# A change to a kernel

A Trainium2 kernel in raw Bass. Each change is traced through the code before it is run; then its result is given, and at the end why.

## The inputs

From the reference program:

~~~python
D_MODEL = 1024
BATCH = 1
SEQ = 256
DEPTH = 2
DEC_BATCH = 8
DEC_SEQ = 4
PAST_LEN = 2048
PAGE_SIZE = 128
N_MIXERS = 2
N_A_LAYERS = (DEPTH + 1) // 2
N_B_LAYERS = DEPTH // 2
MIX_WIDTH = D_MODEL // 2
N_MEM = 256
N_XHEADS = 4
XHEAD_DIM = (D_MODEL // 2) // N_XHEADS
XATTN_WIDTH = N_XHEADS * XHEAD_DIM
CONV_A_WIDTH = 31
CONV_B_WIDTH = 3
N_EXPERTS = 64
TOP_K = 8
N_GROUPS = 8
TOPK_GROUPS = 4
EXPERT_FF = D_MODEL // 4
SHARED_FF = EXPERT_FF
ROUTED_SCALE = 2.5
EXPERT_BLOCK = 128
LN_EPS = 1e-5
DEEPNORM_ALPHA = (2 * DEPTH) ** 0.25
DEEPNORM_BETA = (8 * DEPTH) ** -0.25
kernel_name = "interleaved_conv_memxattn_moe_step"
_drawn_inputs = setup_inputs
def setup_inputs(seed: int = 0) -> dict:
    key = jax.random.key(seed)
    ks = iter(jax.random.split(key, 40))
    def nrm(shape, scale):
        return jax.random.normal(next(ks), shape, jnp.float32) * scale
    d, c, f, e = D_MODEL, MIX_WIDTH, EXPERT_FF, N_EXPERTS
    beta = DEEPNORM_BETA
    win_a = 2 * c + XATTN_WIDTH
    win_b = 3 * c + XATTN_WIDTH
    w_kv = jnp.concatenate([nrm((DEPTH, d, XATTN_WIDTH), d ** -0.5),
                            nrm((DEPTH, d, XATTN_WIDTH), d ** -0.5 * beta)], axis=-1)
    return {
        "x_prompt": nrm((BATCH, SEQ, d), 1.0),
        "x_sample": nrm((DEC_BATCH, DEC_SEQ, d), 1.0),
        "mem_prompt": nrm((BATCH, N_MEM, d), 1.0),
        "cache_mem_k": nrm((DEPTH, DEC_BATCH, N_MEM, N_XHEADS, XHEAD_DIM), 1.0),
        "cache_mem_v": nrm((DEPTH, DEC_BATCH, N_MEM, N_XHEADS, XHEAD_DIM), beta),
        "state_conv_a": nrm((N_A_LAYERS, DEC_BATCH, CONV_A_WIDTH - 1, c), 0.5),
        "state_conv_b": nrm((N_B_LAYERS, DEC_BATCH, CONV_B_WIDTH - 1, c), 0.5),
        "w_in_a": nrm((N_A_LAYERS, d, win_a), d ** -0.5),
        "conv_a_w": nrm((N_A_LAYERS, CONV_A_WIDTH, c), CONV_A_WIDTH ** -0.5),
        "conv_a_b": nrm((N_A_LAYERS, c), 0.02),
        "norm_a_g": 1.0 + nrm((N_A_LAYERS, c), 0.02),
        "norm_a_b": nrm((N_A_LAYERS, c), 0.02),
        "w_in_b": nrm((N_B_LAYERS, d, win_b), d ** -0.5),
        "conv_b_w": nrm((N_B_LAYERS, CONV_B_WIDTH, c), CONV_B_WIDTH ** -0.5),
        "w_kv": w_kv,
        "w_out": nrm((DEPTH, c + XATTN_WIDTH, d), (c + XATTN_WIDTH) ** -0.5 * beta),
        "ln1_g": 1.0 + nrm((DEPTH, d), 0.02),
        "ln1_b": nrm((DEPTH, d), 0.02),
        "w_router": nrm((DEPTH, d, e), d ** -0.5),
        "router_bias": nrm((DEPTH, e), 0.01),
        "w_gate": nrm((DEPTH, e, d, f), d ** -0.5),
        "w_up": nrm((DEPTH, e, d, f), d ** -0.5),
        "w_down": nrm((DEPTH, e, f, d), f ** -0.5 * beta),
        "ws_gate": nrm((DEPTH, d, SHARED_FF), d ** -0.5),
        "ws_up": nrm((DEPTH, d, SHARED_FF), d ** -0.5),
        "ws_down": nrm((DEPTH, SHARED_FF, d), SHARED_FF ** -0.5 * beta),
        "ln2_g": 1.0 + nrm((DEPTH, d), 0.02),
        "ln2_b": nrm((DEPTH, d), 0.02),
    }
def setup_inputs(seed=0):
    import zlib
    import numpy as np
    out = dict(_drawn_inputs(seed))
    spreads = {}
    factors = {'norm_a_b': 2.751}
    for name, (base, spread) in spreads.items():
        noise = np.random.default_rng([zlib.crc32(name.encode()), seed]).standard_normal(out[name].shape)
        drawn = base * np.exp(spread * noise) if base else spread * noise
        out[name] = __import__('jax').numpy.asarray(drawn.astype(out[name].dtype))
    for name, factor in factors.items():
        out[name] = (out[name] * factor).astype(out[name].dtype)
    return out
~~~

## The kernel

This version passes the check below. Parts that the changes do not touch are left out, as marked.

~~~python
from contextlib import ExitStack
import concourse.bass as bass
from concourse import mybir
F32 = mybir.dt.float32
F32R = mybir.dt.float32r
BF16 = mybir.dt.bfloat16
I32 = mybir.dt.int32
ALU = mybir.AluOpType
ACT = mybir.ActivationFunctionType
AX = mybir.AxisListType
P = 128
D = 1024
C = D // P
SEQ, NB, NS = 256, 8, 4
TOK = SEQ + NB * NS
ROWS = [P, P, NB * NS]
START = [0, P, 2 * P]
T = len(ROWS)
CH = 512
CC = CH // P
H, HD, MEM = 4, 128, 256
DEPTH = 2
ALPHA = (2 * DEPTH) ** 0.25
# ... lines 24 to 26 left out
E, FF = 64, 256
GROUPS, TOP_GROUPS, ROUTED = 8, 4, 2.5
PAIRS = E // 2
WIN = 64
PASSES = -(-TOK // WIN)
NPARAM = [34, 3]
BIG = 1e30
# ... lines 34 to 39 stand in the diff
    memory += [(("kv", n, m), "act") for n in range(2) for m in range(2)]
    memory += [(("kT", hp), "act") for hp in range(2)]
    jobs = [(("xT", t, hf), "act" if hf == 0 else "dve") for t in range(T) for hf in range(2)]
    small = [(("params",), "act")] + [(("hist", q), "dve") for q in range(2 if layer == 0 else 1)]
    if layer == 0:
        jobs += [(("g", m), "act") for m in range(4)] + small + [(("a", m), "dve") for m in range(4)]
    else:
        jobs = memory + jobs + [(("c", m), "act") for m in range(4)] + small
        jobs += [(("h", m), "dve") for m in range(4)] + [(("b", m), "act") for m in range(4)]
    jobs += [(("q", m), "act") for m in range(4)]
    if layer == 0:
        jobs += memory
    jobs += [(("newp",), "act"), (("news",), "act")]
    jobs += [(("sc", hp, t), "act") for hp in range(2) for t in range(2)]
    jobs += [(("KT", b, hp), "act") for b in range(NB) for hp in range(2)]
    jobs += [(("scs",), "act")]
    jobs += [(("PT", h), "act") for h in range(H)]
# ... lines 57 to 67 stand in the diff
    table, count, turn = {}, {"pe": 0, "act": 0, "dve": 0}, 0
    for layer in range(DEPTH):
        holder = {}
        for name, drainer in job_list(layer):
            if name == ("scs",):
                bank = BANKS
            else:
                bank, turn = turn % BANKS, turn + 1
# ... lines 76 to 80 left out
JOBS = number_jobs()
def build_program(nc, I, O):
    with ExitStack() as ctx:
        sem = lambda name: ctx.enter_context(nc.semaphore(name))
        sb = lambda name, shape, dt=F32: ctx.enter_context(nc.sbuf_tensor(name, shape, dt))
        ring = sb("ring", [P, SLOTS, 4096])
        x = sb("x", [P, T, D])
        y = sb("y", [P, T, D])
        xT = sb("xT", [P, C, TOK])
        lnp = sb("lnp", [P, 2, D])
        ident = sb("ident", [P, P])
# ... lines 92 to 97 stand in the diff
        tokid = sb("tokid", [P, T])
        thresholds = sb("thresholds", [1, PASSES - 1])
        passes = sb("passes", [1, DEPTH], I32)
        passes_f = sb("passes_f", [1, 8])
        bn = sb("bn", [P, T, 2, 6])
# ... lines 103 to 111 left out
        mb = lambda name, shape, dt=F32: mix.enter_context(nc.sbuf_tensor(name, shape, dt))
# ... lines 113 to 115 left out
        catT = mb("catT", [P, C, TOK])
# ... lines 117 to 124 left out
        qT = mb("qT", [P, H, TOK])
        wr = mb("wr", [P, C, E])
# ... lines 127 to 135 left out
        xb = sb("xb", [P, 2, 3, C, P], BF16)
        xb2 = sb("xb2", [P, C, P], BF16)
        xb2m = sb("xb2m", [P, C, P], BF16)
        slots = sb("slots", [P, PAIRS + 1, 12])
        score = sb("score", [P, T, E])
# ... lines 141 to 159 left out
        mem_loaded = [sem(f"mem_loaded{layer}") for layer in range(DEPTH)]
        small_loaded = [sem(f"small_loaded{layer}") for layer in range(DEPTH)]
        router_loaded = [sem(f"router_loaded{layer}") for layer in range(DEPTH)]
# ... lines 163 to 167 left out
        filled = sem("filled")
        drained = {"act": sem("drained_act"), "dve": sem("drained_dve")}
        dve_seq = sem("dve_seq")
# ... lines 171 to 176 left out
        var_ready = sem("var_ready")
        rstd_ready = sem("rstd_ready")
        ln_done = sem("ln_done")
        conv_ready = sem("conv_ready")
        mix_ready = sem("mix_ready")
        part0_ready = sem("part0_ready")
# ... lines 183 to 205 left out
        added = sem("added")
        more_sems = [{n: sem(f"more_{n}{layer}") for n in (
            "landed", "slotm", "cols", "sel", "gathered", "xs", "slotv", "slots", "gate", "up", "silu", "h", "hT",
            "hTc", "down", "yh", "yl", "combined", "added", "shift")} for layer in range(DEPTH)]
# ... lines 210 to 215 stand in the diff
            eng.wait_ge(filled, JOBS[(layer, *name)][1])
        def wait_drained(eng, layer, *name):
            _, _, drainer, n, _ = JOBS[(layer, *name)]
            eng.wait_ge(drained[drainer], n)
        uses = [0] * SLOTS
        landing = {}
        def tile_plan():
            for layer in range(DEPTH):
# ... lines 224 to 231 left out
        def tile_at(layer, n):
            return ring[:, (FIRST_TILE[layer] + n) % SLOTS, :]
        def wait_tile(eng, layer, n):
            g = FIRST_TILE[layer] + n
            eng.wait_ge(landed[g % SLOTS], landing[g])
        IN_PARTS = [["g", "a", "q"], ["c", "h", "b", "q"]]
        tiles = []
        for layer in range(DEPTH):
            ins = [(("in", i), (part, 3)) for i, part in enumerate(IN_PARTS[layer])]
# ... lines 241 to 248 stand in the diff
            return tiles[layer][n][1]
        def wait_tile_used(eng, g):
            if g < 0:
                return
            layer = int(g >= FIRST_TILE[1])
            n = g - FIRST_TILE[layer]
            if n < MIX_TILES[layer]:
                wait_filled(eng, layer, *last_job(layer, n))
            else:
                pair, part = divmod(n - MIX_TILES[layer], 3)
                eng.wait_ge(tile_used, 2 * (PAIRS * layer + pair) + (2 if part == 2 else 1))
# ... lines 260 to 262 left out
        for layer in range(DEPTH):
# ... lines 264 to 270 left out
        def _(sp):
            sp.dma_start(x[:, 0:2, :], I["x_prompt"][0].rearrange("(t p) d -> p t d", p=P)).then_inc(x_loaded, 16)
            sp.dma_start(x[0:ROWS[2], 2, :], I["x_sample"].rearrange("b s d -> (b s) d")).then_inc(x_loaded, 16)
            def load_tile(layer, n):
                g = FIRST_TILE[layer] + n
                dst = ring[:, g % SLOTS, :]
                wait_tile_used(sp, g - SLOTS)
# ... lines 278 to 302 left out
            for layer in range(DEPTH):
                more = more_sems[layer]
                for n in range(MIX_TILES[layer]):
                    load_tile(layer, n)
                    if n == (2 if layer == 0 else 1):
                        if layer == 1:
                            sp.wait_ge(gathered, PAIRS + 1)
# ... lines 310 to 317 left out
                for b in range(2):
                    for c in range(3):
                        wait_tile_used(sp, g0 + 3 * b + c - SLOTS)
                        load_pair(b, b, c)
                with sp.Fori(1, PAIRS // 2) as j:
                    for b in range(2):
                        for c in range(3):
                            sp.wait_ge(tile_used, 2 * PAIRS * layer + 4 * j + 2 * b - 4 + (2 if c == 2 else 1))
                            load_pair(2 * j + b, b, c)
                sp.wait_ge(passes_ready, layer + 1)
                npass = sp.value_load(passes[0:1, layer:layer + 1], min_val=1, max_val=PASSES)
                with sp.If(npass > 1):
                    sp.wait_ge(added, 6 * PAIRS * (layer + 1))
                    with sp.Fori(1, npass) as p:
                        with sp.Fori(0, PAIRS) as k:
                            sp.wait_ge(more["added"], 6 * PAIRS * (p - 1) + 6 * k + 1)
                            for c in range(3):
                                sp.dma_start(ring[:, c, :].rearrange("p (e n) -> p e n", e=2),
                                             experts[layer][c][bass.ds(2 * k, 2)].rearrange("e p n -> p e n")
# ... lines 337 to 343 stand in the diff
            sp.wait_ge(y_stored, 48)
            sp.wait_ge(stored, 16 * 4 * DEPTH)
            sp.wait_ge(hist_stored, 16)
        @block.gpsimd
        def _(pool):
# ... lines 349 to 369 left out
            pool.affine_select(out=valid[:, 2:3], in_=valid[:, 2:3], compare_op=ALU.is_gt, fill=0.0,
                               base=ROWS[2], pattern=[[0, 1]], channel_multiplier=-1).then_inc(consts_ready, 1)
            load_norm(0)
            pool.dma_start(O[6][0, :, 0:26, :], I["state_conv_a"][0, :, 4:30, :]).then_inc(hist_stored, 16)
            for layer in range(DEPTH):
# ... lines 375 to 387 left out
                pool.wait_ge(ln_done, T * (2 * layer + 1))
                load_norm(2 * layer + 1)
                if layer + 1 < DEPTH:
                    pool.wait_ge(ln_done, T * (2 * layer + 2))
                    load_norm(2 * layer + 2)
        @block.scalar
# ... lines 394 to 401 stand in the diff
                wait_filled(act, layer, *name)
                return psum_of(layer, *name)
            def load_small(layer):
                if layer == 0:
# ... lines 406 to 416 left out
                act.dma_start(wr[:, :, :], I["w_router"][layer].rearrange("(p c) e -> p c e", c=C)
                               ).then_inc(router_loaded[layer], 16)
                act.dma_start(rb[:, :], I["router_bias"][layer:layer + 1, :].to_broadcast([P, E])
                               ).then_inc(router_loaded[layer], 16)
            load_small(0)
            act.wait_ge(consts_ready, 1)
            for layer in range(DEPTH):
                more = more_sems[layer]
                done = drained["act"]
                def drain_memT():
                    for m in range(2):
                        for hf in range(2):
                            b = drain(layer, "memT", m, hf)
                            copy(memT[:, 4 * hf:4 * hf + 4, P * m:P * m + P], b.rearrange("p (c r) -> p c r", c=4)
                                 ).then_inc(done, 1)
                def drain_kv():
                    wait_filled(act, layer, "memT", 1, 1)
                    for n in range(2):
                        for m in range(2):
                            b = drain(layer, "kv", n, m)
                            copy(kv[:, m, 512 * n:512 * n + 512], b).then_inc(done, 1)
                    for hp in range(2):
                        b = drain(layer, "kT", hp)
                        copy(kT[:, 2 * hp:2 * hp + 2, :], b.rearrange("p (h q) -> p h q", h=2)).then_inc(done, 1)
                if layer == 1:
                    drain_memT()
                    norm_std(1)
                    act.wait_ge(ln_done, 6 * layer)
# ... lines 445 to 447 left out
                for t in range(T):
                    b = drain(layer, "xT", t, 0)
                    r = ROWS[t]
                    copy(xT[:, 0:4, START[t]:START[t] + r], b[:, 0:4 * r].rearrange("p (c r) -> p c r", c=4)).then_inc(done, 1)
                for m in range(4):
                    b = drain(layer, "g" if layer == 0 else "c", m)
# ... lines 454 to 457 left out
                if layer == 1:
                    for m in range(4):
                        b = drain(layer, "b", m)
                        copy(ct[:, m, :], b[:, 0:TOK]).then_inc(done, 1)
                for m in range(4):
                    b = drain(layer, "q", m)
                    copy(qT[:, m, :], b[:, 0:TOK]).then_inc(done, 1)
# ... lines 465 to 468 left out
                b = drain(layer, "newp")
                copy(y[0:np_, 2, 0:CH], b[0:np_, :]).then_inc(done, 1)
                b = drain(layer, "news")
                copy(y[0:ns_, 2, CH:2 * CH], b[0:ns_, :]).then_inc(done, 1)
                for j, (hp, t) in enumerate([(hp, t) for hp in range(2) for t in range(2)]):
# ... lines 474 to 479 left out
                    ins.then_inc(done, 1)
                for s in range(NB):
                    for hp in range(2):
                        b = drain(layer, "KT", s, hp)
                        copy(KT[s % 2][:, 2 * hp:2 * hp + 2, :], b.rearrange("p (h q) -> p h q", h=2)
                             ).then_inc(done, 1)
                act.wait_ge(max_ready, 5 * layer + 5)
                act.activation(Ps[:, :], ps[:, BANKS, 0:MEM], ACT.Exp, bias=mx[:, 8:9], scale=SCALE,
                               accum_out=sums[:, 8:9]).then_inc(done, 1)
                for h in range(H):
                    b = drain(layer, "PT", h)
                    copy(PT[:, h, :, :], b.rearrange("p (m q) -> p m q", m=2)).then_inc(done, 1)
                for h in range(H):
                    b = drain(layer, "o", h)
                    copy(catT[:, CC + h, 0:SEQ], b[:, 0:SEQ]).then_inc(done, 1)
                b = drain(layer, "PTs")
# ... lines 496 to 499 left out
                copy(spread[:, :, 36 * (NB - 1):MEM], bv[:, :, NB - 1, :]).then_inc(done, 1)
                b = drain(layer, "os")
                copy(PTs[:, 0, :], b[:, 0:P]).then_inc(done, 1)
                b = drain(layer, "osT")
                copy(catT[:, CC:C, SEQ:TOK], b[:, 0:P].rearrange("p (h q) -> p h q", h=H)).then_inc(done, 1)
                if layer == 0:
                    b = drain(layer, "var")
                    act.activation(sig[:, 1, :], b[:, 0:TOK], ACT.Sqrt, bias=eps[:, :], scale=1.0 / CH).then_inc(done, 1)
                if layer == 0:
                    for cc in range(CC):
                        act.wait_ge(conv_ready, cc + 1)
                        act.activation(catT[:, cc, :], ct[:, cc, :], ACT.Silu, bias=pcol[:, cc, 33:34],
# ... lines 512 to 526 stand in the diff
                    if t < 2:
                        copy(xb[:, t, 1, :, :], rest).then_inc(part1_ready, 1)
                    else:
                        copy(xb2[32:64, :, :], rest)
                        copy(xb2m[0:32, :, :], rest).then_inc(part1_ready, 1)
                for f in range(2):
                    b = drain(layer, "sgate", f)
                    act.activation(sig[:, f, :], b[:, 0:TOK], ACT.Silu).then_inc(done, 1)
# ... lines 535 to 538 left out
                def round_y(k):
                    act.wait_ge(tile_used, 2 * PAIRS * layer + 2 * k + 2)
                    copy(yh[:, :], ps[:, DOWN:DOWN + 2, :].rearrange("p b n -> p (b n)")).then_inc(yh_done, 1)
                def step(k, b):
# ... lines 543 to 546 left out
                    copy(hT[:, :, :], ps[:, SMALL, 0:FF].rearrange("p (f s) -> p f s", f=2)).then_inc(hT_copied, 1)
# ... lines 548 to 575 left out
        def _(dve):
            links = [0]
            def link(ins):
                links[0] += 1
                ins.then_inc(dve_seq, 1)
                dve.wait_ge(dve_seq, links[0])
            done = drained["dve"]
            def drain(layer, *name):
                wait_filled(dve, layer, *name)
                return psum_of(layer, *name)
# ... lines 586 to 590 left out
            def conv_taps(layer, cc, j0, j1):
                w, pw, sw = conv_parts(layer)
                for j in range(j0, j1):
                    for part in range(2):
                        if part == 0:
                            out = catT[:, cc, 0:SEQ]
                            src = cb[:, cc, j:j + SEQ]
                        else:
                            out = catT[:, cc, SEQ:TOK].rearrange("p (b s) -> p b s", b=NB)
                            src = cb[:, cc, pw:pw + NB * sw].rearrange("p (b s) -> p b s", b=NB)[:, :, j:j + NS]
                        if j == 0 and layer == 0:
                            ins = dve.tensor_scalar(out, src, pcol[:, cc, 0:1], pcol[:, cc, 31:32], ALU.mult, ALU.add)
                        elif j == 0:
                            ins = dve.tensor_scalar(out, src, pcol[:, cc, 0:1], None, ALU.mult)
                        else:
                            dve.wait_ge(dve_seq, links[0] - 1)
# ... lines 607 to 621 stand in the diff
                                              ALU.subtract, ALU.mult))
                dve.scalar_tensor_tensor(x[0:r, t, :], x[0:r, t, :], rstd[0:r, t:t + 1], lnp[0:r, 1, :],
                                         ALU.mult, ALU.add).then_inc(ln_done, 1)
            dve.wait_ge(consts_ready, 1)
            for layer in range(DEPTH):
                more = more_sems[layer]
                w, pw, sw = conv_parts(layer)
                for t in range(T):
                    b = drain(layer, "xT", t, 1)
                    r = ROWS[t]
                    dve.tensor_copy(xT[:, 4:8, START[t]:START[t] + r],
                                    b[:, 0:4 * r].rearrange("p (c r) -> p c r", c=4)).then_inc(done, 1)
# ... lines 634 to 636 left out
                for q in range(2 if layer == 0 else 1):
                    b = drain(layer, "hist", q)
# ... lines 639 to 643 left out
                    ins.then_inc(done, 1)
# ... lines 645 to 649 left out
                for m in range(CC):
                    b = drain(layer, "a" if layer == 0 else "h", m)
                    wait_drained(dve, layer, "g" if layer == 0 else "c", m)
                    dve.tensor_tensor(cb[:, m, w - 1:pw], b[:, 0:SEQ], sig[:, m, 0:SEQ], ALU.mult)
                    dve.tensor_tensor(samples[:, m, :, w - 1:sw], b[:, SEQ:TOK].rearrange("p (b s) -> p b s", b=NB),
                                      sig[:, m, SEQ:TOK].rearrange("p (b s) -> p b s", b=NB), ALU.mult
                                      ).then_inc(done, 1)
# ... lines 657 to 670 left out
                def soft_max(j):
                    b = drain(layer, "sc", *order[j])
# ... lines 673 to 683 left out
                def soft_norm_samples():
                    wait_drained(dve, layer, "scs")
                    link(dve.reciprocal(sums[:, 8:9], sums[:, 8:9]))
                    dve.tensor_scalar(Ps[:, :], Ps[:, :], sums[:, 8:9], None, ALU.mult).then_inc(prob_ready, 1)
# ... lines 688 to 693 left out
                drain(layer, "scs")
                link(dve.tensor_reduce(mx[:, 8:9], ps[:, BANKS, 0:MEM], AX.X, ALU.max))
                dve.tensor_scalar(mx[:, 8:9], mx[:, 8:9], -SCALE, None, ALU.mult).then_inc(max_ready, 1)
# ... lines 697 to 702 left out
                if links[0]:
                    dve.wait_ge(dve_seq, links[0])
                dve.memset(spread, 0.0).then_inc(spread_cleared, 1)
                if layer == 0:
                    b = drain(layer, "mean")
# ... lines 708 to 710 left out
                    ins.then_inc(done, 1)
                    wait_drained(dve, layer, "mean")
                    for cc in range(CC):
                        ins = dve.tensor_tensor(catT[:, cc, :], ct[:, cc, :], ct[:, cc, :], ALU.mult)
                    ins.then_inc(centred, 1)
                    wait_drained(dve, layer, "var")
                    link(dve.reciprocal(sig[:, 0, :], sig[:, 1, :]))
                    for cc in range(CC):
                        dve.tensor_tensor(ct[:, cc, :], ct[:, cc, :], sig[:, 0, :], ALU.mult).then_inc(conv_ready, 1)
                else:
# ... lines 721 to 738 stand in the diff
                                    b[:, 0:4 * r].rearrange("p (c r) -> p c r", c=4)).then_inc(done, 1)
                if layer == 0:
                    dve.wait_ge(stored, 16 * 4)
                else:
                    dve.wait_ge(stored, 16 * 8)
                dve.memset(slots[:, :, :], -1.0)
                dve.memset(score[32:64, 2, :], 0.0)
                dve.memset(score[64:128, 2, :], 0.0)
                link(dve.memset(grp[:, :, 8:12], -BIG))
                wait_drained(dve, layer, "logits", T - 1)
                dve.wait_ge(router_loaded[layer], 32)
                rbb = rb[:, :].unsqueeze(1).to_broadcast([P, T, E])
                link(dve.tensor_tensor(cand[:, :, :], score[:, :, :], rbb, ALU.add))
                for t in range(T):
                    for g in range(GROUPS):
                        ins = dve.max(top[:, t, g, :], cand[:, t, 8 * g:8 * g + 8])
                link(ins)
                link(dve.tensor_tensor(grp[:, :, 0:8], top[:, :, 0:8, 0], top[:, :, 0:8, 1], ALU.add))
                for t in range(T):
                    ins = dve.max(top[:, t, 8, :], grp[:, t, 0:8])
                link(ins)
                link(dve.memset(top[:, :, 8, TOP_GROUPS:8], -BIG))
# ... lines 761 to 791 left out
                def rest_after(t):
                    r = ROWS[t]
                    dve.wait_ge(part0_ready, T * layer + t + 1)
                    part0 = xb[:, t, 0, :, :] if t < 2 else xb2[0:r, :, :]
# ... lines 796 to 798 left out
                def part2_of(t):
                    r = ROWS[t]
                    dve.wait_ge(part1_ready, T * layer + t + 1)
                    part1, part2 = (xb[:, t, 1, :, :], xb[:, t, 2, :, :]) if t < 2 else (xb2m[0:r, :, :], xb2[64:96, :, :])
# ... lines 803 to 805 left out
                    rest_after(t)
                for t in range(T):
                    part2_of(t)
                for f in range(2):
# ... lines 810 to 821 stand in the diff
                    dve.scalar_tensor_tensor(cand[0:r, t, :], b[0:r, 0:E], 1.0, mask[0:r, t, :], ALU.add, ALU.mult
                                             ).then_inc(done, 1)
                wait_drained(dve, layer, "rank", T - 1)
                for t in range(T):
                    r = ROWS[t]
                    dve.tensor_scalar(sl[0:r, :, t, 2:4], cand[0:r, t, :].rearrange("p (k h) -> p k h", h=2),
                                      -1.0, None, ALU.add)
                b = drain(layer, "count")
                dve.tensor_reduce(passes_f[:, 0:1], b[0:1, 0:E], AX.X, ALU.max).then_inc(done, 1)
# ... lines 831 to 913 left out
                with dve.If(npass > 1):
# ... lines 915 to 917 left out
                    with dve.Fori(1, npass) as p:
                        dve.wait_ge(more["shift"], p)
                        dve.tensor_scalar(window[:, :], window[:, :], float(WIN), None,
                                          ALU.add).then_inc(more["shift"], 1)
                        with dve.Fori(0, PAIRS) as k:
# ... lines 923 to 932 left out
                            low_y().then_inc(more["yl"], 1)
                            for m in range(6):
                                dve.wait_ge(more["combined"], 6 * n + m + 1)
                                add_back(m).then_inc(more["added"], 1)
# ... lines 937 to 943 stand in the diff
        @block.tensor
        def _(pe):
            def start(layer, *name):
                bank, _, _, _, before = JOBS[(layer, *name)]
                if before is not None:
                    wait_drained(pe, *before)
                return ps[:, bank, :]
            def turn(out, in_, r, c):
                return pe.transpose(out, in_, ident[0:r, 0:r])
            pe.wait_ge(consts_ready, 1)
            pe.wait_ge(x_loaded, 32)
            for layer in range(DEPTH):
# ... lines 956 to 972 stand in the diff
                        mv_ = kv[:, m, :].rearrange("p (j c) -> p c j", c=C)
                        for hf in range(2):
                            b = start(layer, "memT", m, hf)
                            for c in range(4):
                                ins = turn(b[:, P * c:P * c + P], mv_[:, 4 * hf + c, :], P, P)
                            ins.then_inc(filled, 1)
                    wait_drained(pe, layer, "memT", 1, 1)
                    for n in range(2):
                        tn = tile_no(layer, "kv", n)
                        wait_tile(pe, layer, tn)
                        wt = tile_at(layer, tn).rearrange("p (c n) -> p c n", c=C)
                        for m in range(2):
# ... lines 985 to 987 left out
                            ins.then_inc(filled, 1)
                    wait_drained(pe, layer, "kv", 0, 1)
                    for hp in range(2):
# ... lines 991 to 995 left out
                        ins.then_inc(filled, 1)
                def turn_small():
# ... lines 998 to 1000 left out
                    for cc in range(CC):
                        ins = turn(b[:, n * cc:n * cc + n], prow[0:n, P * cc:P * cc + P], n, P)
                    ins.then_inc(filled, 1)
                    for q in range(2 if layer == 0 else 1):
                        b = start(layer, "hist", q)
                        n = (4 if layer == 0 else 8) * (w - 1)
                        for cc in range(CC):
                            ins = turn(b[:, n * cc:n * cc + n], y[0:n, 2, CH * q + P * cc:CH * q + P * cc + P], n, P)
                        ins.then_inc(filled, 1)
# ... lines 1010 to 1016 stand in the diff
                    wait_tile(pe, layer, tile_no(layer, "in", n))
                    wt = tile_at(layer, tile_no(layer, "in", n)).rearrange("p (c n) -> p c n", c=C)
                    for m in range(4):
                        b = start(layer, part, m)
                        for c in range(C):
                            ins = pe.matmul(b[:, 0:TOK], wt[:, c, P * m:P * m + P], xT[:, c, :], start=c == 0, stop=c == C - 1)
                        ins.then_inc(filled, 1)
# ... lines 1024 to 1032 left out
                ins.then_inc(filled, 1)
# ... lines 1034 to 1038 left out
                ins.then_inc(filled, 1)
                wait_drained(pe, layer, "kT", 1)
                wait_drained(pe, layer, "q", 3)
                for hp in range(2):
                    for t in range(2):
# ... lines 1044 to 1048 left out
                        ins.then_inc(filled, 1)
# ... lines 1050 to 1055 left out
                for s in range(NB):
                    if s % 4 == 0:
                        tn = tile_no(layer, "K", s // 4)
                        wait_tile(pe, layer, tn)
                        kt = tile_at(layer, tn).rearrange("p (b m n) -> p b m n", b=4, m=2)
                    for hp in range(2):
# ... lines 1062 to 1067 left out
                        ins.then_inc(filled, 1)
# ... lines 1069 to 1071 left out
                ins.then_inc(filled, 1)
                for h in range(H):
# ... lines 1074 to 1078 left out
                    ins.then_inc(filled, 1)
                wait_drained(pe, layer, "kv", 1, 1)
                for h in range(H):
# ... lines 1082 to 1086 left out
                    ins.then_inc(filled, 1)
# ... lines 1088 to 1091 left out
                ins.then_inc(filled, 1)
                wait_drained(pe, layer, "PTs")
                b = start(layer, "os")
                for s in range(NB):
                    tn = tile_no(layer, "V", s // 4)
                    if s % 4 == 0:
                        wait_tile(pe, layer, tn)
# ... lines 1099 to 1104 left out
                ins.then_inc(filled, 1)
                wait_drained(pe, layer, "os")
                b = start(layer, "osT")
                turn(b[:, 0:P], PTs[:, 0, :], P, P).then_inc(filled, 1)
                if layer == 0:
                    pe.wait_ge(dve_seq, conv_end[0])
                    b = start(layer, "mean")
                    for cc in range(CC):
                        ins = pe.matmul(b[:, 0:TOK], ones[:, :], catT[:, cc, :], start=cc == 0, stop=cc == CC - 1)
                    ins.then_inc(filled, 1)
                    pe.wait_ge(centred, 1)
                    b = start(layer, "var")
                    for cc in range(CC):
                        ins = pe.matmul(b[:, 0:TOK], ones[:, :], catT[:, cc, :], start=cc == 0, stop=cc == CC - 1)
# ... lines 1119 to 1147 stand in the diff
                    wt = tile_at(layer, tn)[:, 2048 * i:2048 * i + 2048].rearrange("p (c j f) -> p c f j", c=C, f=2)
                    for f in range(2):
                        b = start(layer, part, f)
                        for c in range(C):
                            ins = pe.matmul(b[:, 0:TOK], wt[:, c, f, :], xT[:, c, :], start=c == 0, stop=c == C - 1)
                        ins.then_inc(filled, 1)
                tn = tile_no(layer, "sd")
# ... lines 1155 to 1166 stand in the diff
                for t in range(T):
                    r = ROWS[t]
                    b = start(layer, "rank", t)
                    for u in range(t):
                        pe.matmul(b[0:r, 0:E], ones[:, 0:r], mask[:, u, :], start=u == 0, stop=False)
                    pe.matmul(b[0:r, 0:E], tri[0:r, 0:r], mask[0:r, t, :], start=t == 0, stop=True).then_inc(filled, 1)
                b = start(layer, "count")
                for t in range(T):
                    ins = pe.matmul(b[:, 0:E], ones[:, :], mask[:, t, :], start=t == 0, stop=t == T - 1)
                ins.then_inc(filled, 1)
# ... lines 1177 to 1193 left out
                def hidden_mm(slot, b, c0, c1):
                    wt = ring[:, slot:slot + 2, :].rearrange("p u (e c f) -> p e c u f", e=2, c=C)
# ... lines 1196 to 1205 left out
                def down_mm(slot):
                    wt = ring[:, slot, :].rearrange("p (e f n) -> p e f n", e=2, f=2)
# ... lines 1208 to 1304 left out
    arrays, ins = {}, {}
# ... lines 1306 to 1308 left out
        ins[name] = nc.dram_tensor(f"in_{name}", a.shape, mybir.dt.from_np(a.dtype), kind="ExternalInput").ap()
# ... lines 1310 to 1313 left out
~~~

## The check

Each version is built for the chip and then run in the instruction-level simulator with its race detector on. The run must end, and the outputs must be finite and agree with the reference within bounds. A version can fail by a data race, a semaphore race, a deadlock, NaN or inf, wrong values, a read of memory that it has not written, or a refusal by the build. The simulator fills memory that was never written with NaN and refuses most reads of bytes that still belong to an earlier tile.

## Change 1, to the kernel above

~~~diff
--- before.py
+++ after.py
@@ -34,6 +34,8 @@
 SLOTS = 6
 MIX_TILES = [13, 14]
 FIRST_TILE = [0, MIX_TILES[0] + 3 * PAIRS]
+NORM_ORDER = [[2, 0, 1], [0, 1, 2]]
+NORM1_GROUPS = [[2, 0], [1]]
 BANKS = 7
 def job_list(layer):
     memory = [(("memT", m, hf), "act") for m in range(2) for hf in range(2)]
@@ -57,11 +59,12 @@
     jobs += [(("o", h), "act") for h in range(H)]
     jobs += [(("PTs",), "act"), (("os",), "act"), (("osT",), "act")]
     jobs += [(("mean",), "dve"), (("var",), "act")] if layer == 0 else []
-    jobs += [(("out", t, n), "dve") for t in range(T) for n in range(2)]
-    jobs += [(("x1T", t, hf), "act" if hf == 0 else "dve") for t in range(T) for hf in range(2)]
-    jobs += [(("logits", t), "act") for t in range(T)]
+    jobs += [(("out", 2), "dve")] + [(("out", t, n), "dve") for t in range(2) for n in range(2)]
+    for group in NORM1_GROUPS:
+        jobs += [(("x1T", t, hf), "act" if hf == 0 else "dve") for t in group for hf in range(2)]
+        jobs += [(("logits", t), "act") for t in group]
     jobs += [(("sgate", f), "act") for f in range(2)] + [(("sup", f), "dve") for f in range(2)]
-    jobs += [(("sdown", t, n), "dve") for t in range(T) for n in range(2)]
+    jobs += [(("sdown", 2), "dve")] + [(("sdown", t, n), "dve") for t in range(2) for n in range(2)]
     jobs += [(("rank", t), "dve") for t in range(T)] + [(("count",), "dve")]
     return jobs
 def number_jobs():
@@ -92,6 +95,7 @@
         tri = sb("tri", [P, P])
         ones = sb("ones", [P, P])
         eps = sb("eps", [P, 1])
+        spare = sb("spare", [P, 1])
         iota_win = sb("iota_win", [P, WIN])
         iota_tok = sb("iota_tok", [P, TOK])
         valid = sb("valid", [P, T])
@@ -210,6 +214,8 @@
         def wait(eng, s, v):
             if not isinstance(v, int) or v > 0:
                 eng.wait_ge(s, v)
+        def wait_norm(eng, s, q, t):
+            eng.wait_ge(s, T * q + NORM_ORDER[q % 2].index(t) + 1)
         def psum_of(layer, *name):
             return ps[:, JOBS[(layer, *name)][0], :]
         def wait_filled(eng, layer, *name):
@@ -241,8 +247,8 @@
             kvs = [(("kv", n), ("kv", n, 1)) for n in range(2)]
             tiles.append((ins + kvs if layer == 0 else kvs + ins)
                          + [(("K", 0), ("KT", 3, 1)), (("K", 1), ("KT", 7, 1)), (("V", 0), ("os",)), (("V", 1), ("os",)),
-                            (("out", 0), ("out", T - 1, 0)), (("out", 1), ("out", T - 1, 1)),
-                            (("sgu", 0), ("sup", 1)), (("sd", 0), ("sdown", T - 1, 1))])
+                            (("out", 0), ("out", 1, 0)), (("out", 1), ("out", 1, 1)),
+                            (("sgu", 0), ("sup", 1)), (("sd", 0), ("sdown", 1, 1))])
         def tile_no(layer, what, i=0):
             return [name for name, _ in tiles[layer]].index((what, i))
         def last_job(layer, n):
@@ -337,7 +343,7 @@
                                              ).then_inc(more["landed"], 16)
                     sp.wait_ge(ln_done, T * (2 * layer + 2))
             for t in range(2):
-                sp.wait_ge(ln_done, T * (2 * DEPTH - 1) + t + 1)
+                wait_norm(sp, ln_done, 2 * DEPTH - 1, t)
                 sp.dma_start(O[0][0, P * t:P * t + P, :], x[:, t, :]).then_inc(y_stored, 16)
             sp.wait_ge(ln_done, T * 2 * DEPTH)
             sp.dma_start(O[1].rearrange("b s d -> (b s) d"), x[0:ROWS[2], 2, :]).then_inc(y_stored, 16)
@@ -394,8 +400,9 @@
         def _(act):
             copy = lambda out, in_: act.activation(out, in_, ACT.Copy)
             def norm_std(q):
-                for t in range(T):
-                    act.wait_ge(var_ready, T * q + t + 1)
+                act.activation(spare[:, :], eps[:, :], ACT.Sqrt)
+                for t in NORM_ORDER[q % 2]:
+                    wait_norm(act, var_ready, q, t)
                     act.activation(rstd[0:ROWS[t], t:t + 1], mv[0:ROWS[t], t, 1:2], ACT.Sqrt,
                                    bias=eps[0:ROWS[t], :]).then_inc(rstd_ready, 1)
             def drain(layer, *name):
@@ -512,15 +519,18 @@
                                        scale=pcol[:, cc, 32:33]).then_inc(mix_ready, 1)
                 norm_std(2 * layer)
                 act.wait_ge(stored, 16 * (4 * layer + 4))
-                for t in range(T):
-                    b = drain(layer, "x1T", t, 0)
-                    r = ROWS[t]
-                    copy(xT[:, 0:4, START[t]:START[t] + r], b[:, 0:4 * r].rearrange("p (c r) -> p c r", c=4)).then_inc(done, 1)
-                    part0 = xb[:, t, 0, :, :] if t < 2 else xb2[0:r, :, :]
-                    copy(part0, x[0:r, t, :].rearrange("p (j c) -> p c j", c=C)).then_inc(part0_ready, 1)
-                for t in range(T):
-                    b = drain(layer, "logits", t)
-                    act.activation(score[0:ROWS[t], t, :], b[0:ROWS[t], 0:E], ACT.Sigmoid).then_inc(done, 1)
+                for group in NORM1_GROUPS:
+                    for t in group:
+                        b = drain(layer, "x1T", t, 0)
+                        r = ROWS[t]
+                        copy(xT[:, 0:4, START[t]:START[t] + r], b[:, 0:4 * r].rearrange("p (c r) -> p c r", c=4)
+                             ).then_inc(done, 1)
+                    for t in group:
+                        b = drain(layer, "logits", t)
+                        act.activation(score[0:ROWS[t], t, :], b[0:ROWS[t], 0:E], ACT.Sigmoid).then_inc(done, 1)
+                for t in range(T):
+                    part0 = xb[:, t, 0, :, :] if t < 2 else xb2[0:ROWS[t], :, :]
+                    copy(part0, x[0:ROWS[t], t, :].rearrange("p (j c) -> p c j", c=C)).then_inc(part0_ready, 1)
                 for t in range(T):
                     act.wait_ge(rest_ready, T * layer + t + 1)
                     rest = y[0:ROWS[t], t, :].rearrange("p (c j) -> p c j", c=C)
@@ -607,15 +617,29 @@
                             ins = dve.scalar_tensor_tensor(out, src, pcol[:, cc, j:j + 1], out, ALU.mult, ALU.add)
                         ins.then_inc(dve_seq, 1)
                         links[0] += 1
-            def norm_stats(q, src, t):
+            def norm_half(src, t, n):
                 r = ROWS[t]
-                for i in range(2):
-                    ins = dve.bn_stats(bn[0:r, t, i, :], src[0:r, t, 512 * i:512 * i + 512])
-                link(ins)
+                links[0] += 1
+                dve.bn_stats(bn[0:r, t, n, :], src[0:r, t, 512 * n:512 * n + 512]).then_inc(dve_seq, 1)
+            def norm_stats(t):
+                r = ROWS[t]
+                dve.wait_ge(dve_seq, links[0])
                 dve.bn_aggr(mv[0:r, t, :], bn[0:r, t, :, :].rearrange("p a b -> p (a b)")).then_inc(var_ready, 1)
+            def add_strips(out, src, b):
+                r = ROWS[2]
+                for n in range(2):
+                    ov, sv = (v[0:r, 2, 512 * n:512 * n + 512] for v in (out, src))
+                    links[0] += 1
+                    dve.scalar_tensor_tensor(ov, sv, ALPHA, b[64 * n:64 * n + r, :], ALU.mult, ALU.add
+                                             ).then_inc(dve_seq, 1)
+                dve.wait_ge(dve_seq, links[0])
+                for n in range(2):
+                    ov = out[0:r, 2, 512 * n:512 * n + 512]
+                    ins = dve.tensor_tensor(ov, ov, b[64 * n + 32:64 * n + 32 + r, :], ALU.add)
+                return ins
             def norm_apply(q, src, t):
                 r = ROWS[t]
-                dve.wait_ge(rstd_ready, T * q + t + 1)
+                wait_norm(dve, rstd_ready, q, t)
                 link(dve.reciprocal(rstd[0:r, t:t + 1], rstd[0:r, t:t + 1]))
                 dve.wait_ge(ln_loaded, 32 * (q + 1))
                 link(dve.scalar_tensor_tensor(x[0:r, t, :], src[0:r, t, :], mv[0:r, t, 0:1], lnp[0:r, 0, :],
@@ -721,18 +745,23 @@
                     wait_drained(dve, layer, "b", 3)
                     for cc in range(CC):
                         dve.tensor_tensor(catT[:, cc, :], catT[:, cc, :], ct[:, cc, :], ALU.mult).then_inc(mix_ready, 1)
-                for t in range(T):
+                add_strips(x, x, drain(layer, "out", 2)).then_inc(done, 1)
+                wait_drained(dve, layer, "out", 2)
+                norm_half(x, 2, 0)
+                norm_half(x, 2, 1)
+                norm_stats(2)
+                for t, before in ((0, 2), (1, 0)):
                     for n in range(2):
-                        r = ROWS[t]
                         b = drain(layer, "out", t, n)
-                        xv = x[0:r, t, 512 * n:512 * n + 512]
-                        dve.scalar_tensor_tensor(xv, xv, ALPHA, b[0:r, :], ALU.mult, ALU.add).then_inc(done, 1)
-                    wait_drained(dve, layer, "out", t, 1)
-                    norm_stats(2 * layer, x, t)
-                    if t > 0:
-                        norm_apply(2 * layer, x, t - 1)
-                norm_apply(2 * layer, x, T - 1)
-                for t in range(T):
+                        xv = x[:, t, 512 * n:512 * n + 512]
+                        dve.scalar_tensor_tensor(xv, xv, ALPHA, b, ALU.mult, ALU.add).then_inc(done, 1)
+                        wait_drained(dve, layer, "out", t, n)
+                        norm_half(x, t, n)
+                        if n == 0:
+                            norm_apply(2 * layer, x, before)
+                    norm_stats(t)
+                norm_apply(2 * layer, x, 1)
+                for t in NORM_ORDER[0]:
                     b = drain(layer, "x1T", t, 1)
                     r = ROWS[t]
                     dve.tensor_copy(xT[:, 4:8, START[t]:START[t] + r],
@@ -810,12 +839,12 @@
                     b = drain(layer, "sup", f)
                     wait_drained(dve, layer, "sgate", f)
                     dve.tensor_tensor(qT[:, f, :], b[:, 0:TOK], sig[:, f, :], ALU.mult).then_inc(done, 1)
-                for t in range(T):
+                add_strips(y, x, drain(layer, "sdown", 2)).then_inc(done, 1)
+                for t in range(2):
                     for n in range(2):
-                        r = ROWS[t]
                         b = drain(layer, "sdown", t, n)
-                        dve.scalar_tensor_tensor(y[0:r, t, 512 * n:512 * n + 512], x[0:r, t, 512 * n:512 * n + 512],
-                                                 ALPHA, b[0:r, :], ALU.mult, ALU.add).then_inc(done, 1)
+                        dve.scalar_tensor_tensor(y[:, t, 512 * n:512 * n + 512], x[:, t, 512 * n:512 * n + 512],
+                                                 ALPHA, b, ALU.mult, ALU.add).then_inc(done, 1)
                 for t in range(T):
                     r = ROWS[t]
                     b = drain(layer, "rank", t)
@@ -937,7 +966,9 @@
                             dve.wait_ge(more["added"], 6 * n + 7)
                 dve.wait_ge(added, 6 * PAIRS * (layer + 1))
                 for t in range(T):
-                    norm_stats(2 * layer + 1, y, t)
+                    norm_half(y, t, 0)
+                    norm_half(y, t, 1)
+                    norm_stats(t)
                     if t > 0:
                         norm_apply(2 * layer + 1, y, t - 1)
                 norm_apply(2 * layer + 1, y, T - 1)
@@ -956,17 +987,24 @@
                 more = more_sems[layer]
                 w = WIDTH[layer]
                 pw, sw = SEQ + w - 1, NS + w - 1
-                def transpose_x(name, q):
-                    for t in range(T):
-                        if q >= 0:
-                            pe.wait_ge(ln_done, T * q + t + 1)
-                        r = ROWS[t]
-                        xv = x[0:r, t, :].rearrange("p (j c) -> p c j", c=C)
-                        for hf in range(2):
-                            b = start(layer, name, t, hf)
-                            for c in range(4):
-                                ins = turn(b[:, r * c:r * c + r], xv[:, 4 * hf + c, :], r, P)
-                            ins.then_inc(filled, 1)
+                def transpose_x(name, q, t):
+                    if q >= 0:
+                        wait_norm(pe, ln_done, q, t)
+                    r = ROWS[t]
+                    xv = x[0:r, t, :].rearrange("p (j c) -> p c j", c=C)
+                    for hf in range(2):
+                        b = start(layer, name, t, hf)
+                        for c in range(4):
+                            ins = turn(b[:, r * c:r * c + r], xv[:, 4 * hf + c, :], r, P)
+                        ins.then_inc(filled, 1)
+                def strips(b, lhs, w, chunks):
+                    for c in range(0, chunks, 2):
+                        for n in range(2):
+                            for odd in range(2):
+                                g = 32 * (2 * n + odd)
+                                ins = pe.matmul(b[g:g + 32, :], lhs[:, c + odd, START[2]:TOK], w[n][:, c + odd, :],
+                                                start=c == 0, stop=c == chunks - 2)
+                    return ins
                 def project_memory():
                     pe.wait_ge(mem_loaded[layer], 16)
                     for m in range(2):
@@ -1010,7 +1048,8 @@
                 if layer == 1:
                     pe.wait_ge(added, 6 * PAIRS * layer)
                     project_memory()
-                transpose_x("xT", 2 * layer - 1)
+                for t in range(T):
+                    transpose_x("xT", 2 * layer - 1, t)
                 wait_drained(pe, layer, "xT", T - 1, 0)
                 wait_drained(pe, layer, "xT", T - 1, 1)
                 for n, part in enumerate(IN_PARTS[layer]):
@@ -1119,29 +1158,32 @@
                     ins.then_inc(filled, 1)
                 wait_drained(pe, layer, "osT")
                 pe.wait_ge(mix_ready, 4 * layer + 4)
-                for t in range(T):
+                wo = []
+                for n in range(2):
+                    tn = tile_no(layer, "out", n)
+                    wait_tile(pe, layer, tn)
+                    wo.append(tile_at(layer, tn).rearrange("p (c n) -> p c n", c=C))
+                strips(start(layer, "out", 2), catT, wo, C).then_inc(filled, 1)
+                for t in range(2):
                     for n in range(2):
-                        tn = tile_no(layer, "out", n)
-                        if t == 0:
-                            wait_tile(pe, layer, tn)
-                        wt = tile_at(layer, tn).rearrange("p (c n) -> p c n", c=C)
-                        r = ROWS[t]
                         b = start(layer, "out", t, n)
                         for c in range(C):
-                            ins = pe.matmul(b[0:r, :], catT[:, c, START[t]:START[t] + r], wt[:, c, :],
+                            ins = pe.matmul(b, catT[:, c, START[t]:START[t] + P], wo[n][:, c, :],
                                             start=c == 0, stop=c == C - 1)
                         ins.then_inc(filled, 1)
-                transpose_x("x1T", 2 * layer)
-                wait_drained(pe, layer, "x1T", T - 1, 0)
-                wait_drained(pe, layer, "x1T", T - 1, 1)
-                pe.wait_ge(router_loaded[layer], 32)
-                for t in range(T):
-                    r = ROWS[t]
-                    b = start(layer, "logits", t)
-                    for c in range(C):
-                        ins = pe.matmul(b[0:r, 0:E], xT[:, c, START[t]:START[t] + r], wr[:, c, :],
-                                        start=c == 0, stop=c == C - 1)
-                    ins.then_inc(filled, 1)
+                for group in NORM1_GROUPS:
+                    for t in group:
+                        transpose_x("x1T", 2 * layer, t)
+                    pe.wait_ge(router_loaded[layer], 32)
+                    for t in group:
+                        wait_drained(pe, layer, "x1T", t, 0)
+                        wait_drained(pe, layer, "x1T", t, 1)
+                        r = ROWS[t]
+                        b = start(layer, "logits", t)
+                        for c in range(C):
+                            ins = pe.matmul(b[0:r, 0:E], xT[:, c, START[t]:START[t] + r], wr[:, c, :],
+                                            start=c == 0, stop=c == C - 1)
+                        ins.then_inc(filled, 1)
                 tn = tile_no(layer, "sgu")
                 wait_tile(pe, layer, tn)
                 for i, part in enumerate(["sgate", "sup"]):
@@ -1155,12 +1197,13 @@
                 wait_tile(pe, layer, tn)
                 wt = tile_at(layer, tn)[:, 0:2048].rearrange("p (f n) -> p f n", f=2)
                 wait_drained(pe, layer, "sup", 1)
-                for t in range(T):
-                    r = ROWS[t]
+                strips(start(layer, "sdown", 2), qT, [wt[:, :, 512 * n:512 * n + 512] for n in range(2)], 2
+                       ).then_inc(filled, 1)
+                for t in range(2):
                     for n in range(2):
                         b = start(layer, "sdown", t, n)
                         for f in range(2):
-                            ins = pe.matmul(b[0:r, :], qT[:, f, START[t]:START[t] + r], wt[:, f, 512 * n:512 * n + 512],
+                            ins = pe.matmul(b, qT[:, f, START[t]:START[t] + P], wt[:, f, 512 * n:512 * n + 512],
                                             start=f == 0, stop=f == 1)
                         ins.then_inc(filled, 1)
                 pe.wait_ge(mask_ready, layer + 1)
~~~

### Trace

1. Hunks in order.
- Constants: `NORM_ORDER = [[2, 0, 1], [0, 1, 2]]`, `NORM1_GROUPS = [[2, 0], [1]]`.
- `job_list`: `("out", 2)` and `("sdown", 2)` become single jobs; x1T and logits jobs run by group.
- `spare` [P, 1] is added.
- `wait_norm` indexes semaphore counts by norm order.
- Ring tiles: last jobs become `("out", 1, n)` and `("sdown", 1, 1)`.
- SP: final stores use `wait_norm`.
- ACT: dummy Sqrt into `spare`; norms in the new order; x1T and logits by group; the part0 copies follow the groups.
- DVE helpers: `norm_half`, `norm_stats`, `add_strips`, `norm_apply`.
- DVE body: out, norm, x1T, sdown and the second norm.
- PE: `transpose_x` per t, `strips`, out, grouped x1T/logits, sdown.

2. Job order against PE issue. From out onward the list gives out 2; out 00, 01, 10, 11; x1T 2/0, 2/1, 0/0, 0/1; logits 2, logits 0; x1T 1/0, 1/1; logits 1; sgate, sup; sdown 2; sdown 00 to 11. PE issues `strips(start(layer, "out", 2)...)`, then t = 0, 1, then per group the transposes followed by the logits. The increments of `filled` match one for one. ACT drains x1T 2/0, 0/0, logits 2, logits 0, x1T 1/0, logits 1, which is list order. DVE drains out 2, out 0, out 1, x1T in `NORM_ORDER[0]` = 2, 0, 1, then sup and sdown. The producers' counters agree with the list.

3. `strips` for out. Eight chunks: c = 0, 2, 4, 6; g = 0 (n 0, even), 32 (n 0, odd), 64 (n 1, even), 96 (n 1, odd). Each quadrant gets start at c = 0, two middle matmuls, and stop at c = 6. Do the four starts clear one another in one bank? The Trainium skill's PSUM page states that the bits are cleared per bank and written 32-partition quadrant, so four groups in four quadrants are independent. The lhs is [128, 32] at tokens 256 to 287 and the rhs is [128, 512]; the output is one bank wide. All operands are F32 starting at partition 0, so every matmul uses the full row range and only column tiles differ.

4. `strips` for sdown: chunks = 2, so c = 0 only, with start and stop both true, qT[:, 0] and qT[:, 1] in separate quadrants. `wait_drained(pe, layer, "sup", 1)` stands in front. Complete.

5. `add_strips`. Pass one writes out[0:32, 2, half] from SBUF src and PSUM partitions 0:32 or 64:96; pass two adds partitions 32:64 or 96:128. Is this a two-quadrant hazard? The skill's Vector engine page limits that hang to two SBUF tensor inputs, and here one input is PSUM. Between the passes `dve.wait_ge(dve_seq, links[0])` covers both increments. The last add increments `done`, and VectorE is strict FIFO, so the earlier add precedes it. Before the statistics stands `wait_drained(dve, layer, "out", 2)`.

6. Norm counts, q = 0. DVE raises `var_ready` for t = 2, 0, 1: values 1, 2, 3. ACT's `norm_std` waits 1 (t 2), 2 (t 0), 3 (t 1) and raises `rstd_ready` in the same order. `norm_apply` runs for 2 (in t = 0, n = 0), 0 (in t = 1, n = 0), then 1, so `ln_done` 1, 2, 3 means 2, 0, 1; PE's `wait_norm` asks 1, 2, 3 respectively. For odd q the order is 0, 1, 2, which the stores match. `norm_half` increments `dve_seq` twice per t, and `norm_stats` waits before `bn_aggr`. No cycle appears: `norm_apply(2)` needs only ACT's Sqrt, issued after earlier mixing work.

7. Small items. `spare` is written by ACT alone and read nowhere; `eps` is covered by `consts_ready`. Tile out n is last used by out 1 n and sd by sdown 1 1, so the reuse entries are right. The part0 copies now follow all x1T drains, hence all `ln_done`; `part0_ready` still counts 0, 1, 2.

8. Readers of the reordered logits. The order is now 2, 0, 1. Which waits name logits by index? DVE has, unchanged, `wait_drained(dve, layer, "logits", T - 1)`, that is ("logits", 2). Formerly this was the last of the three, so its ACT count implied all three. In the new list it is the first. If n is the ACT count of logits 2, logits 0 has n + 1, x1T 1/0 has n + 2 and logits 1 has n + 3. DVE proceeds at n.

9. What follows the wait: `dve.wait_ge(router_loaded[layer], 32)`, which concerns DMA, then `link(dve.tensor_tensor(cand[:, :, :], score[:, :, :], rbb, ALU.add))`. This reads score for t = 0, 1 and 2. ACT writes `score[0:ROWS[t], t, :]` with Sigmoid when draining logits t.

10. Does another wait order logits 0 or 1 before that read? DVE's earlier drain of x1T 1/1 waits for `filled` from PE, which PE reaches after issuing logits 0, but `filled` says nothing about ACT's Sigmoid. PE's x1T 1 may need a bank from seven jobs back; from the list that is out 1 1 for x1T 1/0 and x1T 2/0 for x1T 1/1, neither of them logits 0. For logits 1 the case is stronger: PE starts it only after `wait_drained(pe, layer, "x1T", t, 1)`, which DVE itself satisfies shortly before the read. After that drain DVE has only the `stored` wait, four memsets, the stale logits wait and the router wait; these lines are printed without a gap. `stored` counts output DMAs from the mixer, and ACT already waited for the same count before x1T. Nothing closes it.

11. Timing, layer 0. After DVE's x1T 1/1 copy, PE must run eight matmuls and ACT a Sigmoid before score t = 1 exists, while DVE runs short memsets. The read probably comes before the write, meeting unwritten bytes; on any schedule the two accesses are unordered.

12. Other T − 1 waits: `wait_drained(pe, layer, "xT", T - 1, ...)` belongs to xT, which keeps order 0, 1, 2; rank T − 1 also keeps its order. Those hold.

13. Weighing. The strips, norm counts and tile releases hold. The stale logits wait leaves ACT's writes of score[:, 0] and score[:, 1] unordered with DVE's full read; this is certain under every schedule, whereas an unwritten read or NaN depends on timing. A data race on `score` is expected first.

Verdict before the run: it fails with a data race (chance of passing: 3 in 100).

### Result

The version read memory that it had not written, or went out of bounds.

~~~text
RuntimeError: Attempt to read data for sbuf tensor score (id: 51) accessed memory that's potentially conflicting with
  - cb (line 116, 
~~~

## Trying a fix

Steps 8 to 10 found this fault. The cut message names `score` (id 51), read by the `cand` add; `cb` (line 116) is the conflicting tensor. The repair must wait for logits 1, last in ACT's order, which also covers logits 2 and 0.

~~~diff
--- before.py
+++ after.py
@@ -775,5 +775,5 @@
                 dve.memset(score[64:128, 2, :], 0.0)
                 link(dve.memset(grp[:, :, 8:12], -BIG))
-                wait_drained(dve, layer, "logits", T - 1)
+                wait_drained(dve, layer, "logits", NORM1_GROUPS[-1][-1])
                 dve.wait_ge(router_loaded[layer], 32)
                 rbb = rb[:, :].unsqueeze(1).to_broadcast([P, T, E])
~~~

The count for logits 1 comes after the Sigmoids of logits 2 and 0 on ACT, so all used rows of `score` are written before the add. No cycle arises: before logits 1, ACT and PE need only the x1T copies that DVE has already issued. No space is added. The remaining risk is a second fault behind the first, in the `sdown` strips or the later norms, whose printed counts and bank order appear sound. Chance of passing: 86 in 100.

The patched version passed the check.

The pass confirms that waiting for logits 1 suffices in the simulator; the patched version was not run on a chip. The rest of the change was tested only as a whole. The patch cures the fault and gives up no legitimate overlap, since the add reads all three tiles. "need only the x1T copies that DVE has already issued" is false: PE also waits for `router_loaded` and ACT's own x1T copies. No printed line needs the same mend.

## Why change 1 failed

The deciding rule comes from the code: a drain count covers the jobs of that draining engine listed up to it, not those listed after it. In the first kernel the list ended with tile 2, so `T - 1` covered all three Sigmoids. A chip would be harmed: the Trainium skill's overview says engines run in parallel and only semaphores order them, so stale bytes of an earlier tensor could become scores.

The trace in hindsight. Step 13 chose the wrong consequence. It said the race is "certain under every schedule, whereas an unwritten read or NaN depends on timing", assuming unchecked that the race would be reported first.

Step 11 already held the opposing evidence: "The read probably comes before the write". PE's `wait_drained(pe, layer, "x1T", t, 1)` puts eight matmuls and a Sigmoid after DVE's last x1T copy, against four memsets. The check states that the simulator refuses bytes still belonging to an earlier tile, which pointed to a refused read.

Step 6 said that `norm_apply(2)` "needs only ACT's Sqrt". It also waits at `dve.wait_ge(ln_loaded, 32 * (q + 1))`. The printed waits before the `load_norm` calls are for the `ln_done` counts of earlier norms, so its finding of no cycle likely stands. The drain numbers of step 8 and the banks of step 10, seven jobs back, hold.

To carry over. When jobs on a counted semaphore are reordered, check every wait that names the formerly last job, including consumers the diff leaves untouched. If the missing order lets a read come before the first write of reused memory, weigh the checker's refusal of that read ahead of a race report.
